# A change to a kernel

A Trainium2 kernel in raw Bass. Each change is traced through the code before it is run; then its result is given, and at the end why.

## The inputs

From the reference program:

~~~python
D_MODEL = 1024
BATCH = 1
SEQ = 256
DEPTH = 1
N_MEM = 256
MIX_WIDTH = D_MODEL
ML_HEADS = 4
ML_WIDTH = MIX_WIDTH // 2
ML_HEAD_DIM = ML_WIDTH // ML_HEADS
ML_CHUNK = 64
ML_CONV = 4
SWA_HEAD_DIM = 64
SWA_WIDTH = MIX_WIDTH - ML_WIDTH
SWA_HEADS = SWA_WIDTH // SWA_HEAD_DIM
SWA_KV_HEADS = SWA_HEADS // 4
SWA_GROUP = SWA_HEADS // SWA_KV_HEADS
SWA_KV_WIDTH = SWA_KV_HEADS * SWA_HEAD_DIM
WINDOW = 128
BLOCK = 128
REL_BUCKETS = 32
REL_MAX_DIST = 128
XA_HEADS = 4
XA_HEAD_DIM = D_MODEL // XA_HEADS
D_FF = 256 * ((8 * D_MODEL // 3 + 255) // 256)
FFN_CONV = 3
ALPHA = (2.0 * DEPTH) ** 0.25
BETA = (8.0 * DEPTH) ** -0.25
EPS = 1e-5
IN_SPLITS = (2 * ML_WIDTH, 3 * ML_WIDTH, 4 * ML_WIDTH, 4 * ML_WIDTH + ML_HEADS, 4 * ML_WIDTH + 2 * ML_HEADS, 4 * ML_WIDTH + 2 * ML_HEADS + SWA_WIDTH, 4 * ML_WIDTH + 2 * ML_HEADS + SWA_WIDTH + SWA_KV_WIDTH)
N_IN = IN_SPLITS[-1] + SWA_KV_WIDTH
f32 = jnp.float32
SC_WIDTH = D_MODEL // 4
SC_GROUPS = 4
SC_KERNEL = 3
def setup_inputs(seed=0):
    out = dict(first_inputs(seed))
    for name, value in second_inputs(seed + 1).items():
        if name != "x":
            out[name + "_2"] = value
    return out
def setup_inputs(seed=0):
    import zlib
    import numpy as np
    out = dict(_drawn_inputs(seed))
    spreads = {}
    factors = {'ml_conv_b': 8.0,
     'ml_i_bias': 42.468,
     'ml_norm_g': 4.99,
     'swa_sinks': 8.0,
     'ffn_conv_b': 5.156,
     'ssm_conv_b_2': 8.0,
     'ssm_d_2': 4.127,
     'ssm_norm_w_2': 5.217}
    for name, (base, spread) in spreads.items():
        noise = np.random.default_rng([zlib.crc32(name.encode()), seed]).standard_normal(out[name].shape)
        drawn = base * np.exp(spread * noise) if base else spread * noise
        out[name] = __import__('jax').numpy.asarray(drawn.astype(out[name].dtype))
    for name, factor in factors.items():
        out[name] = (out[name] * factor).astype(out[name].dtype)
    return out
~~~

## The kernel

This version passes the check below. Parts that the changes do not touch are left out, as marked.

~~~python
from contextlib import ExitStack
import numpy as np
import concourse.bass as bass
from concourse import mybir
F32 = mybir.dt.float32
F32R = mybir.dt.float32r
ALU = mybir.AluOpType
ACT = mybir.ActivationFunctionType
AX = mybir.AxisListType.X
T = 256
ALPHA = 2.0 ** 0.25
LN_EPS = 1e-5
RMS_EPS = 1e-6
BIG = 1e30
HALF = 4
NRAW = 6
NHL = 4
AHEAD = 2
VEC = {}
def _vec_layout():
    at = 0
    for name, n in (("ml_conv_w", 32), ("ml_conv_b", 8), ("ml_norm_g", 4), ("ln1_g", 8), ("ln1_b", 8),
                    ("ln2_g", 8), ("ln2_b", 8), ("ln3_g", 8), ("ln3_b", 8), ("ffn_conv_w", 132),
                    ("ffn_conv_b", 44), ("c", 8), ("mod_b", 48), ("g_pre_mix", 8), ("g_post_mix", 8),
                    ("g_pre_ffn", 8), ("g_post_ffn", 8), ("sc_conv_w", 6), ("ssm_conv_w", 24),
                    ("ssm_conv_b", 6), ("ssm_norm_w", 4), ("ssm_d", 4), ("sinks", 8), ("w_if", 64),
                    ("w_dt", 64), ("ib", 1), ("fb", 1), ("dtb", 1), ("alog", 1), ("rel", 8)):
        VEC[name] = at
        at += n
    return at
NV = _vec_layout()
CON = {"ident": 0, "mneg": 128, "mstrict": 256, "tri": 384, "ones": 512, "o1024": 640, "o128": 768,
       "o256": 896}
NC_ = 1024
class Queue:
    def __init__(self, sem):
        self.sem, self.n, self.todo, self.seen = sem, 0, [], {}
    def wait(self, *tokens):
        need = {}
        for t in tokens:
            if t is not None:
                k = id(t[0])
                if t[1] > self.seen.get(k, 0) and t[1] > need.get(k, (None, 0))[1]:
                    need[k] = t
        for k, (sem, v) in need.items():
            self.seen[k] = v
            self.todo.append(lambda e, s=sem, v=v: e.wait_ge(s, v))
    def do(self, fn, *tokens, inc=True):
        self.wait(*tokens)
        if not inc:
            self.todo.append(fn)
            return None
        self.n += 1
        self.todo.append(lambda e: fn(e).then_inc(self.sem, 1))
        return (self.sem, self.n)
    def now(self):
        return (self.sem, self.n)
class Bank:
    def __init__(self, ap):
        self.ap, self.free = ap, []
class Banks:
    def __init__(self, banks):
        self.banks, self.i = banks, 0
    def get(self):
        b = self.banks[self.i % len(self.banks)]
        self.i += 1
        return b
def build(nc, A, out):
    with ExitStack() as ctx:
        def sb(name, cols, dt=F32):
            return ctx.enter_context(nc.sbuf_tensor(name, [128, cols], dt))
        def sem(name):
            return ctx.enter_context(nc.semaphore(name))
        PE, AC, DV, SP, GP = (Queue(sem(n)) for n in ("s_pe", "s_act", "s_dve", "s_sp", "s_pool"))
        con = sb("con", NC_)
        vec = sb("vec", NV)
        raw = sb("raw", NRAW * 1024)
        hir = sb("hir", NHL * 1024, F32R)
        lor = sb("lor", NHL * 1024, F32R)
        X = sb("X", 2048)[:, :].rearrange("p (k t) -> p k t", t=T)
        INH = sb("INH", 2048, F32R)[:, :].rearrange("p (k t) -> p k t", t=T)
        INL = sb("INL", 2048, F32R)[:, :].rearrange("p (k t) -> p k t", t=T)
        HIH = sb("HIH", 22 * T, F32R)[:, :].rearrange("p (k t) -> p k t", t=T)
        HIL = sb("HIL", 22 * T, F32R)[:, :].rearrange("p (k t) -> p k t", t=T)
        SQ = sb("SQ", 1024)[:, :].rearrange("p (a n) -> p a n", a=2)
        st = sb("st", 4 * T)[:, :].rearrange("p (a t) -> p a t", t=T)
        FA_N = 58 * 256
        FA = sb("FA", FA_N)
        SMALL = sb("small", 448)
        MACC = sb("macc", 2048)
        bk = [Bank(ctx.enter_context(nc.psum_tensor(f"ps{i}", [128, 512], F32))[:, :]) for i in range(8)]
        lin, att = Banks(bk[0:3]), Banks(bk[3:8])
        ROWS = [SQ[:, i // 2, (i % 2) * T:(i % 2 + 1) * T] for i in range(4)] + [st[:, i, :] for i in range(3)]
        at = [0]
        def fa(blocks):
            v = FA[:, at[0] * 256:(at[0] + blocks) * 256]
            at[0] += blocks
            assert at[0] * 256 <= FA_N, at[0]
            return v
        def fat(blocks):
            return fa(blocks).rearrange("p (k t) -> p k t", t=T)
        def C(name, n=128, p=128):
            return con[0:p, CON[name]:CON[name] + n]
        def V(name, i=0, n=1, p=128):
            return vec[0:p, VEC[name] + i:VEC[name] + i + n]
        def act(o, i, f, *w, **kw):
            return AC.do(lambda e: e.activation(o, i, f, **kw), *w)
        def tt(o, a, b, op, *w):
            return DV.do(lambda e: e.tensor_tensor(o, a, b, op), *w)
        def ts(o, a, s1, s2, op0, op1, *w):
            if op1 is None:
                return DV.do(lambda e: e.tensor_scalar(o, a, s1, None, op0), *w)
            return DV.do(lambda e: e.tensor_scalar(o, a, s1, s2, op0, op1), *w)
        def stt(o, a, s, b, op0, op1, *w):
            return DV.do(lambda e: e.scalar_tensor_tensor(out=o, in0=a, scalar=s, in1=b, op0=op0, op1=op1), *w)
        def copy(o, i, *w):
            return DV.do(lambda e: e.tensor_copy(o, i), *w)
        def recip(o, i, *w):
            return DV.do(lambda e: e.reciprocal(o, i), *w)
        def rstd(o, v, eps, *w):
            t = ts(o, v, eps, None, ALU.add, None, *w)
            return t, recip(o, o, act(o, o, ACT.Sqrt, t))
        def mm(o, l, r, *w, start=True, stop=True, inc=False):
            return PE.do(lambda e: e.matmul(o, l, r, start=start, stop=stop, skip_group_check=True), *w, inc=inc)
        def tr(o, i, ident, *w, inc=False):
            return PE.do(lambda e: e.transpose(o, i, ident), *w, inc=inc)
        nsem = [0]
        def dma(o, i, *w, s=None, q=None):
            if s is None:
                nsem[0] += 1
                s = sem(f"s_d{nsem[0]}")
            q = q or SP
            q.wait(*w)
            q.todo.append(lambda e: e.dma_start(o, i).then_inc(s, 16))
            return (s, 16)
        t_con = dma(con[:, :], A["consts"])
        t_vec = dma(vec[:, :], A["vecs"])
        t_x = dma(X, A["xT"].rearrange("(k p) t -> p k t", p=128))
        plan = []
        mods = [(g, k) for g in range(6) for k in range(8)]
        def add_mod(n):
            for _ in range(n):
                if mods:
                    g, k = mods.pop(0)
                    plan.append((("mod", g, k), A["mod_w_2"][k * 128:(k + 1) * 128, g * 1024:(g + 1) * 1024], 0, None))
        def plain(w, c0, k0, n):
            return [(slice(0, 128), slice(0, n), slice(0, 256),
                     w[k0 * 128:(k0 + n) * 128, c0:c0 + 256].rearrange("(k p) c -> p k c", p=128))]
        def add(key, w, c0, kt, mod=0):
            for k0 in range(0, kt, HALF):
                n = min(HALF, kt - k0)
                plan.append(((key, k0), plain(w, c0, k0, n), n, True))
            add_mod(mod)
        def add2(key, w, c0, key1, w1, c1, kt=8, mod=0):
            for k0 in range(0, kt, HALF):
                plan.append(((key, k0), plain(w, c0, k0, HALF), HALF, True))
                plan.append(((key1, k0), plain(w1, c1, k0, HALF), HALF, True))
            add_mod(mod)
        w_in, w_out, w2 = A["w_in"], A["w_out"], A["w_in_2"]
# ... lines 160 to 164 left out
        for c in range(2):
            for k0 in (0, 4):
                parts = [(slice(0, 128), slice(0, 4), slice(128 * g, 128 * g + 128),
                          w_in[k0 * 128:(k0 + 4) * 128, 2056 + 256 * g + 128 * c:2056 + 256 * g + 128 * c + 128]
                          .rearrange("(k p) c -> p k c", p=128)) for g in range(2)]
                plan.append(((("sq", c), k0), parts, 4, "pairs"))
            add_mod(2)
        for c in range(2):
            add(("o", c), w_in, 1536 + 256 * c, 8, mod=2)
        for k0 in (0, 4):
            plan.append(((("mem", 0), k0), [(slice(0, 128), slice(0, 4), slice(0, 256),
                         A["memT"][k0 * 128:(k0 + 4) * 128, :].rearrange("(k p) t -> p k t", p=128))], 4, False))
        for c in range(8):
            add(("kv", c), A["xa_wkv"], 256 * c, 8, mod=1)
        for c in range(4):
            plan.append(((("wout", c), 0), plain(w_out, 256 * c, 0, 4), 4, True))
            parts = [(slice(64 * g, 64 * g + 64), slice(0, 4), slice(0, 256),
                      w_out[512 + 256 * g:768 + 256 * g, 256 * c:256 * c + 256]
                      .rearrange("(j p) c -> p j c", p=64)) for g in range(2)]
            plan.append(((("wout", c), 4), parts, 4, True))
            add_mod(2)
        add2(("xq", 0), A["xa_wq"], 0, ("xq", 1), A["xa_wq"], 256, mod=2)
# ... lines 187 to 198 left out
        P2 = {"scb": 0, "scc": 256, "scx": 512, "q": 768, "k": 1024, "v": 1280, "z0": 1536, "z1": 1792,
              "xs0": 2048, "xs1": 2304, "bc": 2560}
        assert not mods, mods
        add2(("q", 2), w2, P2["q"], ("k", 2), w2, P2["k"])
        for n in ("v", "xs0", "xs1", "bc", "scc", "scx", "scb", "z0", "z1"):
            add((n, 2), w2, P2[n], 8)
        for c in range(8):
            add(("gl", c), w2, 2824 + 256 * c, 8)
        for c in range(4):
            add(("gl", 8 + c), w2, 2824 + 2048 + 256 * c, 8)
            add(("ya", c), A["w_sc_out"], 256 * c, 2)
            add(("yb", c), A["w_sb_out"], 256 * c, 2)
            add(("yc", c), A["w_ssm_out"], 256 * c, 4)
        for c in range(4):
            add(("wo", c), A["w_o"], 256 * c, 8)
        for c in range(11):
            if c == 0:
                add2(("fi", 0), A["w_ffn_in"], 0, ("fi", 11), A["w_ffn_in"], 2816)
                continue
            add(("fi", c), A["w_ffn_in"], 256 * c, 8)
            add(("fi", 11 + c), A["w_ffn_in"], 2816 + 256 * c, 8)
        for c in range(4):
            add(("fo", c), A["w_ffn_out"], 256 * c, 22)
        rsem = [sem(f"s_r{i}") for i in range(NRAW)]
        rval = [0] * NRAW
        rfree = [[] for _ in range(NRAW)]
        hfree = [[] for _ in range(NHL)]
        where = {}
        loaded = [0]
        staged = [0]
        used = [0]
        nhl = [0]
        def rawv(s):
            return raw[:, s * 1024:(s + 1) * 1024].rearrange("p (k c) -> p k c", c=256)
        def hlv(tile, s):
            return tile[:, s * 1024:(s + 1) * 1024].rearrange("p (k c) -> p k c", c=256)
        MOD = SMALL[:, 168:424]
        SC = MOD[:, 64:72]
        GM = MOD[:, 72:104]
        t_sc = act(SC, V("c", n=8), ACT.Silu, t_vec)
        mfree = [[], []]
        t_md = []
        def mod_step(g, k, w, t):
            acc = MACC[:, (g % 2) * 1024:(g % 2) * 1024 + 1024]
            if k == 0:
                t = ts(acc, w, SC[:, 0:1], None, ALU.mult, None, t, t_sc, *mfree[g % 2])
            else:
                t = stt(acc, w, SC[:, k:k + 1], acc, ALU.mult, ALU.add, t, DV.now())
            if k == 7:
                b = att.get()
                PE.wait(t, t_con, *b.free)
                for j in range(8):
                    tm = mm(b.ap[:, j:j + 1], acc[:, j * 128:(j + 1) * 128], con[:, CON["ones"]:CON["ones"] + 1], inc=j == 7)
                mfree[g % 2] = [tm]
                tmd = tt(MOD[:, 8 * g:8 * g + 8], b.ap[:, 0:8], V("mod_b", 8 * g, 8), ALU.add, tm, t_vec)
                b.free = [tmd]
                t_md.append(tmd)
            return t
        def load():
            i = loaded[0]
            loaded[0] += 1
            s = i % NRAW
            if plan[i][3] is None:
                rval[s] += 16
                dma(raw[:, s * 1024:(s + 1) * 1024], plan[i][1], *rfree[s], s=rsem[s])
            for ps, ks, cs, src in plan[i][1] if plan[i][3] is not None else ():
                rval[s] += 16
                dma(rawv(s)[ps, ks, cs], src, *rfree[s], s=rsem[s])
            where[i] = (s, (rsem[s], rval[s]))
        def stage():
            i = staged[0]
            if i >= len(plan):
                return
            while loaded[0] <= min(i, len(plan) - 1):
                load()
            staged[0] += 1
            key, _, n, kind = plan[i]
            s, t = where[i]
            if kind is None:
                rfree[s] = [mod_step(key[1], key[2], raw[:, s * 1024:(s + 1) * 1024], t)]
                return
            src = rawv(s)[:, 0:n, :]
            if kind:
                h = nhl[0] % NHL
                nhl[0] += 1
                hi, lo, fr = hlv(hir, h)[:, 0:n, :], hlv(lor, h)[:, 0:n, :], hfree[h]
            else:
                h = None
                hi, lo, fr = HIH[:, key[1]:key[1] + n, :], HIL[:, key[1]:key[1] + n, :], []
            if kind == "pairs":
                for j in range(2):
                    sv = src.rearrange("p k (g j d) -> p k g j d", g=2, j=2)[:, :, :, j, :]
                    hv, lv = (x[:, :, 128 * j:128 * j + 128].rearrange("p k (g d) -> p k g d", g=2) for x in (hi, lo))
                    a = act(hv, sv, ACT.Copy, t, *fr)
                    b = tt(lv, sv, hv.bitcast(F32), ALU.subtract, t, a, *fr)
            else:
                a = act(hi, src, ACT.Copy, t, *fr)
                b = tt(lo, src, hi.bitcast(F32), ALU.subtract, t, a, *fr)
            rfree[s] = [a, b]
            where[i] = (h, a, b)
        def take(key, k0):
            while plan[used[0]][3] is None:
                used[0] += 1
            i = used[0]
            assert plan[i][0] == (key, k0), (plan[i][0], key, k0)
            used[0] += 1
            while staged[0] <= i:
                stage()
            n = sum(1 for p in plan[i + 1:staged[0]] if p[3] is not None)
            while n < AHEAD and staged[0] < len(plan):
                n += plan[staged[0]][3] is not None
                stage()
            return i
        def weights(key, k0):
            i = take(key, k0)
            h, a, b = where[i]
            return h, hlv(hir, h), hlv(lor, h), a, b
        class Inp:
            def __init__(self, hi, lo):
                self.hi, self.lo, self.tok, self.free = hi, lo, {}, []
            def put(self, k, n, src, *w):
                a = act(self.hi[:, k:k + n, :], src, ACT.Copy, *w, *self.free)
                b = tt(self.lo[:, k:k + n, :], src, self.hi[:, k:k + n, :].bitcast(F32), ALU.subtract,
                       a, *w, *self.free)
                for j in range(k, k + n):
                    self.tok[j] = (a, b)
                return b
        def three(o, lh, ll, rh, rl, start, stop):
            mm(o, lh, rh, start=start, stop=False)
            mm(o, lh, rl, start=False, stop=False)
            return PE.do(lambda e: e.matmul(o, ll, rh, start=False, stop=stop, skip_group_check=True), inc=stop)
        def linears(keys, kt, x, outs=None):
            bs = [lin.get() for _ in keys]
            default = lambda p: [(p[:, 0:256], "f", lambda w, k: w[:, k, 0:128]),
                                 (p[:, 256:512], "f", lambda w, k: w[:, k, 128:256])]
            oo = [(outs or default)(b.ap) for b in bs]
            first = [True] * len(keys)
            done = [None] * len(keys)
            for b in bs:
                PE.wait(*b.free)
            for k0 in range(0, kt, HALF):
                n = min(HALF, kt - k0)
                ws = []
                for key in keys:
                    ws.append(weights(key, k0))
                for k in range(n):
                    kk = k0 + k
                    last = kk == kt - 1
                    for c, (h, hi, lo, ta, tb) in enumerate(ws):
                        PE.wait(ta, tb, *x.tok[kk])
                        for o, kind, *rest in oo[c]:
                            if kind == "f":
                                cv = rest[0]
                                done[c] = three(o, cv(hi, k), cv(lo, k), x.hi[:, kk, :], x.lo[:, kk, :], first[c], last)
                            else:
                                tk = slice(rest[0] * 128, rest[0] * 128 + 128)
                                cv = rest[1]
                                done[c] = three(o, x.hi[:, kk, tk], x.lo[:, kk, tk], cv(hi, k), cv(lo, k), first[c], last)
                            first[c] = False
                        if k == n - 1:
                            if not last:
                                fn = PE.todo.pop()
                                hfree[h] = [PE.do(fn)]
                            else:
                                hfree[h] = [done[c]]
            return list(zip(bs, done))
        def linear(key, kt, x, outs=None):
            return linears([key], kt, x, outs)[0]
        def wide2(ap):
            return ap.rearrange("p (b t) -> p b t", t=T)
        ts_x = [(t_x,)] * 8
        xin = Inp(INH, INL)
        for k in range(0, 8, 4):
            xin.put(k, 4, X[:, k:k + 4, :], t_x)
        def conv2(o, ps, K, wname, bname, nb, i, *w):
            wv = lambda j, b: V(wname, j * nb + i + b)
            t = [None, None]
            for b in range(2):
                p = ps[:, b * T:(b + 1) * T]
                t[b] = act(o[:, b, :], p, ACT.Identity, *w, scale=wv(K - 1, b), bias=V(bname, i + b))
            t = [t[1], t[1]]
            for s in range(1, K):
                for b in range(2):
                    p = ps[:, b * T:(b + 1) * T]
                    t[b] = stt(o[:, b, s:T], p[:, 0:T - s], wv(K - 1 - s, b), o[:, b, s:T],
                               ALU.mult, ALU.add, t[b])
            return t
        KC = fat(8)
        VC = fa(8).rearrange("p (m c) -> p m c", m=2)
        base = at[0]
        QK = fat(8)
        VM = fa(4).rearrange("p (m c) -> p m c", m=2)
        OG = fat(4)
        SQT = fat(4)
        SKV = fat(2)
        SVT = SKV[:, 1, :].rearrange("p (m c) -> p m c", m=2)
        BI = fat(8)
        tmp0 = at[0]
        UC = SMALL[:, 0:8].rearrange("p (m h) -> p m h", m=2)
        g = lin.get()
        PE.wait(t_vec, t_x)
        for n in range(2):
            for k in range(8):
                tg = mm(g.ap[0:4, n * T:(n + 1) * T], vec[:, VEC["w_if"] + 8 * k + 4 * n:VEC["w_if"] + 8 * k + 4 * n + 4],
                        X[:, k, :], start=k == 0, stop=k == 7, inc=(n == 1 and k == 7))
        ig, fg, ab, ex, lf, Fc, U = (v[0:4, :] for v in ROWS)
        t1 = ts(ig, g.ap[0:4, 0:T], V("ib", p=4), None, ALU.add, None, tg, t_vec)
        t2 = ts(fg, g.ap[0:4, T:2 * T], V("fb", p=4), None, ALU.add, None)
        g.free = [t2]
# ... lines 408 to 417 left out
        def bias_table():
# ... lines 419 to 426 left out
            scr = nc.dram_tensor("toeplitz", [8, 128, 384], F32)
# ... lines 428 to 430 left out
            for h in range(8):
                src = bass.AP(tensor=sv.tensor, offset=h * 128 * 384 + 127, ap=[[383, 128], [1, 256]])
                ts_.append(dma(BI[:, h, :], src, t, q=GP))
            return ts_
        t_bi = bias_table()
# ... lines 436 to 451 left out
        b.free = [t_skv]
# ... lines 453 to 461 left out
        mix.free = [PE.now()]
# ... lines 463 to 468 left out
        def mem_kv():
            for c in range(4):
                b, t = linear(("kv", c), 8, mem)
                b.free = [act(KC[:, 2 * c:2 * c + 2, :], wide2(b.ap), ACT.Copy, t)]
                t_kc.append(b.free[0])
                yield
            for c in range(4):
                b, t = linear(("kv", 4 + c), 8, mem, lambda p: [
                    (p[:, 256 * m:256 * m + 256], "t", m, lambda w, k: w[:, k, :]) for m in range(2)])
                b.free = [act(VC[:, :, 256 * c:256 * c + 256], wide2(b.ap), ACT.Copy, t)]
                t_kc.append(b.free[0])
                yield
        at[0] = tmp0
        AR = fa(3).rearrange("p (h n) -> p h n", h=2)
        WW = fa(3).rearrange("p (h n) -> p h n", h=2)
        EM = fat(2)
        HH = fat(2)
        DN = fat(2)
        ml_end = at[0]
        def mlstm():
            b = att.get()
            PE.wait(t9, t_con, *b.free)
            for m in range(2):
                t = tr(b.ap[:, 4 * m:4 * m + 4], U[:, m * 128:m * 128 + 128], con[0:4, 0:4], inc=(m == 1))
            t_uc = copy(UC, b.ap[:, 0:8].rearrange("p (m h) -> p m h", m=2), t)
            b.free = [t_uc]
            fr = [*t_bi]
            for hp in range(2):
                h0 = 2 * hp
                bm, bf = att.get(), att.get()
                PE.wait(*bm.free, t10)
                for h in range(2):
                    tm = mm(bm.ap[:, h * T:(h + 1) * T], con[0:4, h0 + h:h0 + h + 1].to_broadcast([4, 128]), Mx, inc=h == 1)
                PE.wait(*bf.free, t_fm)
                for h in range(2):
                    tf = mm(bf.ap[:, h * T:(h + 1) * T], con[0:4, h0 + h:h0 + h + 1].to_broadcast([4, 128]), FM, inc=h == 1)
                m3 = wide2(bm.ap)
                mn = C("mneg").unsqueeze(1).to_broadcast([128, 2, 128])
                a1 = tt(AR[:, :, 0:128], m3[:, :, 0:128], mn, ALU.add, tm, *fr)
                a2 = tt(AR[:, :, 256:384], m3[:, :, 128:256], mn, ALU.add)
                a3 = copy(AR[:, :, 128:256], m3[:, :, 128:256])
                bm.free = [a3]
                t_em = act(EM, wide2(bf.ap), ACT.Exp, tf, *fr, scale=-1.0)
                bf.free = [t_em]
                tw = None
                for h in range(2):
                    act(WW[:, h, 0:256], AR[:, h, 0:256], ACT.Exp, a3, t_uc, *fr, scale=-1.0, bias=UC[:, 0, h0 + h:h0 + h + 1])
                    tw = act(WW[:, h, 256:384], AR[:, h, 256:384], ACT.Exp, scale=-1.0, bias=UC[:, 1, h0 + h:h0 + h + 1])
                yield
# ... lines 518 to 536 left out
                for h in range(2):
                    cs = slice((h0 + h) * 128, (h0 + h + 1) * 128)
                    mm(n3[:, h, :], VM[:, 0, cs], WW[:, h, 0:256], start=True, stop=False)
                    tn = mm(n3[:, h, 128:256], VM[:, 1, cs], WW[:, h, 256:384], start=False, stop=True, inc=h == 1)
                t = act(DN, d3, ACT.Abs, td, *fr)
                bd.free = [t]
                t = tt(DN, DN, EM, ALU.max, t, t_em)
# ... lines 544 to 551 left out
                bu.free = [tc]
                tq = act(DN, HH, ACT.Square, tc)
                yield
                bv = att.get()
                t = mm(bv.ap, C("o128"), DN.rearrange("p h t -> p (h t)"), tq, *bv.free, inc=True)
                t0, t = rstd(DN, wide2(bv.ap), LN_EPS, t)
                bv.free = [t0]
# ... lines 559 to 561 left out
                tp = mix.put(h0, 2, OG[:, h0:h0 + 2, :], to)
                fr = [tp, PE.now()]
                yield
        def swa():
            at[0] = tmp0
            LG = fa(6).rearrange("p (j n) -> p j n", j=4)
            PT = fa(6).rearrange("p (x j q) -> p x j q", x=3, j=4)
            SM = SMALL[:, 8:40]
            mx, nm, rs, es = (SM[:, 8 * i:8 * i + 8].rearrange("p (n j) -> p n j", n=2) for i in range(4))
            fr = [PE.now(), DV.now(), AC.now()]
            bo = [att.get(), att.get()]
            for gg in range(2):
                P = slice(64 * gg, 64 * gg + 64)
                ba, b0, b1 = bk[3 + (att.i) % 5], None, None
                b0 = att.get()
                if b0 in bo:
                    b0 = att.get()
                while b0 in bo:
                    b0 = att.get()
                PE.wait(*b0.free, t_sq, t_skv)
                for j in range(4):
                    t0 = mm(b0.ap[:, j * 128:(j + 1) * 128], SQT[P, j, 0:128], SKV[P, 0, 0:128], inc=j == 3)
                tl = stt(LG[:, :, 0:128], b0.ap.rearrange("p (j n) -> p j n", j=4), 0.125, BI[:, 4 * gg:4 * gg + 4, 128:256],
                         ALU.mult, ALU.add, t0, *t_bi, *fr)
                b0.free = [tl]
                for jj in range(2):
                    b1 = att.get()
                    while b1 in bo:
                        b1 = att.get()
                    PE.wait(*b1.free)
                    for j in range(2):
                        t1_ = mm(b1.ap[:, j * 256:(j + 1) * 256], SQT[P, 2 * jj + j, 128:256], SKV[P, 0, 0:256], inc=j == 1)
                    tl = stt(LG[:, 2 * jj:2 * jj + 2, 128:384], wide2(b1.ap), 0.125, BI[:, 4 * gg + 2 * jj:4 * gg + 2 * jj + 2, :],
                             ALU.mult, ALU.add, t1_)
                    b1.free = [tl]
                ta = DV.do(lambda e: e.tensor_reduce(mx[:, 0, :], LG[:, :, 0:128], AX, ALU.max), tl)
                ta = DV.do(lambda e: e.tensor_reduce(mx[:, 1, :], LG[:, :, 128:384], AX, ALU.max))
                sk = V("sinks", 4 * gg, 4)
                for n in range(2):
                    ta_ = tt(mx[:, n, :], mx[:, n, :], sk, ALU.max, ta)
                tn_ = ts(nm, mx, -1.0, None, ALU.mult, None, ta_)
                for n in range(2):
                    te = tt(es[:, n, :], sk, nm[:, n, :], ALU.add, tn_)
                for n in range(2):
                    for j in range(4):
                        v = LG[:, j, 0:128] if n == 0 else LG[:, j, 128:384]
                        tx = act(v, v, ACT.Exp, tn_, te, bias=nm[:, n, j:j + 1], accum_out=rs[:, n, j:j + 1])
                te = act(es, es, ACT.Exp)
                yield
                t = tt(rs, rs, es, ALU.add, tx, te)
                t = recip(rs, rs, t)
                for n in range(2):
                    for j in range(4):
                        v = LG[:, j, 0:128] if n == 0 else LG[:, j, 128:384]
                        tpr = ts(v, v, rs[:, n, j:j + 1], None, ALU.mult, None, t)
                yield
                for x in range(3):
                    bt = att.get()
                    while bt in bo:
                        bt = att.get()
                    PE.wait(*bt.free, tpr)
                    for j in range(4):
                        t = tr(bt.ap[:, j * 128:(j + 1) * 128], LG[:, j, x * 128:(x + 1) * 128], C("ident"), inc=j == 3)
                    tpt = act(PT[:, x, :, :], bt.ap.rearrange("p (j q) -> p j q", j=4), ACT.Copy, t, *fr)
                    bt.free = [tpt]
                yield
                PE.wait(tpt, *bo[0].free, *bo[1].free)
                mm(bo[0].ap[P, :], SVT[:, 0, P], PT[:, 0, :, :])
                mm(bo[1].ap[P, :], SVT[:, 0, P], PT[:, 1, :, :], start=True, stop=False)
                to = mm(bo[1].ap[P, :], SVT[:, 1, P], PT[:, 2, :, :], start=False, stop=True, inc=True)
                fr = [to, tpt]
            for n in range(2):
                tq = copy(SQT[:, :, n * 128:(n + 1) * 128], bo[n].ap.rearrange("p (j q) -> p j q", j=4), to)
                bo[n].free = [tq]
            mix.put(4, 4, SQT, tq)
            yield
        def interleave(main, filler):
            for _ in main:
                next(filler, None)
        fill = mem_kv()
        interleave(mlstm(), fill)
        interleave(swa(), fill)
        for _ in fill:
            pass
        ssum = [None]
        def resid(c, b, t, alpha=ALPHA):
            xc = X[:, 2 * c:2 * c + 2, :]
            t = stt(xc, xc, alpha, wide2(b.ap), ALU.mult, ALU.add, t, t_x)
            b.free = [t]
            return t
        sqf = [[], []]
        stb = {}
        def stats(c, src, t, mean):
            q = act(SQ[:, c % 2, :].rearrange("p (b t) -> p b t", t=T), src, ACT.Square, t, *sqf[c % 2])
            if c == 0:
                stb["b"] = att.get()
                PE.wait(t_con, *stb["b"].free)
            b = stb["b"].ap
            if mean:
                for j in range(2):
                    mm(b[:, 0:T], C("o1024"), src[:, j, :], t, start=c == 0 and j == 0, stop=c == 3 and j == 1)
            for j in range(2):
                tq = mm(b[:, T:2 * T], C("o1024"), SQ[:, c % 2, j * T:(j + 1) * T], q,
                        start=c == 0 and j == 0 and not mean, stop=c == 3 and j == 1, inc=j == 1)
            sqf[c % 2] = [tq]
            return tq
        def finish(mean, eps, t):
            b = stb["b"]
            if mean:
                a = copy(st[:, 0, :], b.ap[:, 0:T], t)
                a = tt(st[:, 2, :], st[:, 0, :], st[:, 0, :], ALU.mult, a)
                a = stt(st[:, 2, :], b.ap[:, T:2 * T], eps, st[:, 2, :], ALU.add, ALU.subtract, a)
                b.free = [a]
                a = ts(st[:, 2, :], st[:, 2, :], eps, None, ALU.max, None, a)
            else:
                a = ts(st[:, 2, :], b.ap[:, T:2 * T], eps, None, ALU.add, None, t)
                b.free = [a]
            return recip(st[:, 1, :], st[:, 2, :], act(st[:, 2, :], st[:, 2, :], ACT.Sqrt, a))
        def bc(i, n=2):
            return st[:, i, :].unsqueeze(1).to_broadcast([128, n, T])
        def scaled(c, dst, gcol, bcol, inp, a):
            for b_ in range(2):
                k = 2 * c + b_
                if inp is not None:
                    h = act(inp.hi[:, k, :], dst[:, b_, :], ACT.Identity, a, t_vec, *inp.free, scale=gcol(k), bias=bcol(k))
            for b_ in range(2):
                k = 2 * c + b_
                x = ts(dst[:, b_, :], dst[:, b_, :], gcol(k), bcol(k), ALU.mult, ALU.add, a, t_vec,
                       *([h] if inp is not None else []))
            return x, (h if inp is not None else None)
        def layer_norm(gn, bn, inp, t):
            t = finish(True, LN_EPS, t)
            out_ = []
            pend = []
            def low(c, x, h):
                xc = X[:, 2 * c:2 * c + 2, :]
                b = tt(inp.lo[:, 2 * c:2 * c + 2, :], xc, inp.hi[:, 2 * c:2 * c + 2, :].bitcast(F32), ALU.subtract,
                       x, h, *inp.free)
                for j in range(2 * c, 2 * c + 2):
                    inp.tok[j] = (h, b)
            for c in range(4):
                xc = X[:, 2 * c:2 * c + 2, :]
                a = tt(xc, xc, bc(0), ALU.subtract, t)
                a = tt(xc, xc, bc(1), ALU.mult, a)
                out_.append(a)
                for p in pend:
                    x, h = scaled(p, X[:, 2 * p:2 * p + 2, :], lambda k: V(gn, k), lambda k: V(bn, k), inp, out_[p])
                    if inp is not None:
                        low(p, x, h)
                pend = [c]
            x, h = scaled(3, X[:, 6:8, :], lambda k: V(gn, k), lambda k: V(bn, k), inp, out_[3])
            if inp is not None:
                low(3, x, h)
            return x
        for c in range(4):
            b, t = linear(("wout", c), 8, mix)
            t = resid(c, b, t)
            t = stats(c, X[:, 2 * c:2 * c + 2, :], t, True)
        x1 = Inp(INH, INL)
        x1.free = [PE.now()]
        layer_norm("ln1_g", "ln1_b", x1, t)
        at[0] = base
        QC = fat(8)
        PX = fa(4).rearrange("p (s n m) -> p s n m", s=2, n=2)
        PY = fa(4).rearrange("p (s m q) -> p s m q", s=2, m=2)
        SX = SMALL[:, 40:168]
        ph = [PE.now(), DV.now(), AC.now()]
        tqc = []
        two = linears([("xq", 0), ("xq", 1)], 8, x1)
        for c in range(4):
            b, t = two[c] if c < 2 else linear(("xq", c), 8, x1)
            tqc.append(copy(QC[:, 2 * c:2 * c + 2, :], wide2(b.ap), t, *ph))
            b.free = [tqc[-1]]
        oc = Inp(INH, INL)
        oc.free = [PE.now()]
        OCF = fat(8)
        def xattn():
            lg = {}
            pr = {}
            pf = [[], []]
            yf = [[], []]
            for i in range(6):
                if i < 4:
                    h = i
                    b = att.get()
                    PE.wait(*b.free, tqc[h], *t_kc)
                    for n in range(2):
                        for d in range(2):
                            t = mm(b.ap[:, n * T:(n + 1) * T], QC[:, 2 * h + d, n * 128:(n + 1) * 128], KC[:, 2 * h + d, :],
                                   start=d == 0, stop=d == 1, inc=(n == 1 and d == 1))
                    mxx, nmx, rsx = (SX[:, 32 * h + 2 * k:32 * h + 2 * k + 2] for k in range(3))
                    t = DV.do(lambda e, b=b, mxx=mxx: e.tensor_reduce(mxx, wide2(b.ap), AX, ALU.max), t, *ph)
# ... lines 754 to 762 left out
                if 1 <= i < 5:
# ... lines 764 to 766 left out
                    for m in range(2):
                        for n in range(2):
                            t = tr(b.ap[:, m * T + n * 128:m * T + n * 128 + 128], PX[:, h % 2, n, m * 128:m * 128 + 128],
                                   C("ident"), inc=(m == 1 and n == 1))
                    pf[h % 2] = [t]
                    pr[h] = act(PY[:, h % 2, :, :], wide2(b.ap), ACT.Copy, t, *yf[h % 2])
                    b.free = [pr[h]]
                if i >= 2:
# ... lines 775 to 777 left out
                    for d in range(2):
                        for m in range(2):
                            t = mm(b.ap[:, d * T:(d + 1) * T], VC[:, m, h * 256 + d * 128:h * 256 + d * 128 + 128],
                                   PY[:, h % 2, m, :], start=m == 0, stop=m == 1, inc=(d == 1 and m == 1))
                    yf[h % 2] = [t]
                    t = copy(OCF[:, 2 * h:2 * h + 2, :], wide2(b.ap), t, *ph)
# ... lines 784 to 793 left out
        x2.free = [PE.now()]
        layer_norm("ln2_g", "ln2_b", x2, t)
        at[0] = base
        NG = 3
        GA = [fat(2) for _ in range(NG)]
        GB = [fat(2) for _ in range(NG)]
        gfree = [[PE.now(), DV.now(), AC.now()] for _ in range(NG)]
        hid = Inp(HIH, HIL)
        hid.free = [PE.now()]
        two = linears([("up", 0), ("up", 11)], 8, x2)
        for c in range(11):
            s = c % NG
            b, t = linear(("up", c), 8, x2) if c else two[0]
            tc = conv2(GA[s], b.ap, 3, "ffn_conv_w", "ffn_conv_b", 44, 2 * c, t, *gfree[s])
            b.free = tc
            tgl = act(GA[s], GA[s], ACT.Gelu_apprx_tanh, *tc)
            b, t = linear(("up", 11 + c), 8, x2) if c else two[1]
            tc = conv2(GB[s], b.ap, 3, "ffn_conv_w", "ffn_conv_b", 44, 22 + 2 * c, t)
            b.free = tc
# ... lines 813 to 825 left out
        HB = fat(4)
# ... lines 827 to 835 left out
            def tail(c, a):
                hb = HB[:, 2 * (c % 2):2 * (c % 2) + 2, :]
                x, h = scaled(c, hb, gc, sc, inp, a)
                b = tt(inp.lo[:, 2 * c:2 * c + 2, :], hb, inp.hi[:, 2 * c:2 * c + 2, :].bitcast(F32), ALU.subtract, x, h,
                       *inp.free)
                hf[c % 2] = [b]
                for j in range(2 * c, 2 * c + 2):
                    inp.tok[j] = (h, b)
# ... lines 844 to 851 left out
        h1.free = [PE.now()]
        pre_norm(0, 0, h1, t_x3)
        at[0] = base2 = 0
        Z = fat(4)
        Q2, K2 = fat(2), fat(2)
        V2 = fa(2).rearrange("p (m c) -> p m c", m=2)
        XS = fat(4)
        BCT = fat(2)
        XD = fa(4).rearrange("p (m c) -> p m c", m=2)
        SCB, SCC = fat(2), fat(2)
# ... lines 862 to 872 left out
        bdt.free = [t]
# ... lines 874 to 889 left out
        DC = MOD[:, 128:160].rearrange("p (x m h) -> p x m h", x=2, m=2)
        b = att.get()
        PE.wait(*b.free, t_nac, t_dt)
        for x, src in enumerate((dt, nac)):
            for m in range(2):
                t = tr(b.ap[:, 16 * x + 8 * m:16 * x + 8 * m + 8], src[:, m * 128:(m + 1) * 128], con[0:8, 0:8], inc=(x == 1 and m == 1))
        t_dc = copy(MOD[:, 128:160], b.ap[:, 0:32], t)
        b.free = [t_dc]
        def ev(name, dst, func=None, got=None):
            b, t = got or linear((name, 2), 8, h1)
            if func is not None:
                t = act(dst, wide2(b.ap), func, t)
            else:
                t = copy(dst, wide2(b.ap), t)
            b.free = [t]
            return t
# ... lines 906 to 911 left out
        b.free = [t_v2]
        t_xs = []
        for i, (n, dst) in enumerate((("xs0", XS[:, 0:2, :]), ("xs1", XS[:, 2:4, :]), ("bc", BCT))):
            b, t = linear((n, 2), 8, h1)
            tc = conv2(dst, b.ap, 4, "ssm_conv_w", "ssm_conv_b", 6, 2 * i, t)
# ... lines 917 to 923 left out
        b.free = [t]
        b, t2_ = linear(("scx", 2), 8, h1)
        t = tt(SCC, SCC, wide2(b.ap), ALU.mult, t, t2_)
        b.free = [t]
# ... lines 928 to 936 left out
        b.free = [t]
# ... lines 938 to 941 left out
        GLS = fat(16)
        t_gl = {}
        def gates():
            for c in range(8):
                b, t = linear(("gl", c), 8, h1)
                t_gl[c] = act(GLS[:, 2 * c:2 * c + 2, :], wide2(b.ap), ACT.Sigmoid, t, *ph)
                b.free = [t_gl[c]]
                yield
        ZT = fa(3).rearrange("p (h n) -> p h n", h=2)
        LK = fa(3).rearrange("p (h n) -> p h n", h=2)
        LM = fa(3).rearrange("p (h n) -> p h n", h=2)
        tmp3 = at[0]
        def sbreak():
            fr = []
            ms = C("mstrict").unsqueeze(1).to_broadcast([128, 2, 128])
            for hp in range(2):
                b0 = [att.get(), att.get()]
                for h in range(2):
                    P = slice(64 * h, 64 * h + 64)
                    PE.wait(*b0[h].free, t_q2, t_k2)
                    mm(b0[h].ap[:, 0:256], K2[P, hp, 0:128], Q2[P, hp, :])
                    t = mm(b0[h].ap[:, 256:384], K2[P, hp, 128:256], Q2[P, hp, 128:256], inc=True)
                    tz = ts(ZT[:, h, :], b0[h].ap[:, 0:384], 0.125, None, ALU.mult, None, t, *fr)
                    b0[h].free = [tz]
                ta = act(LK, ZT, ACT.Abs, tz, *fr)
                t = act(LK, LK, ACT.Exp, ta, scale=-1.0)
                t = act(LK, LK, ACT.Ln, t, bias=1.0)
                t = stt(LK, ZT, 0.0, LK, ALU.max, ALU.add, t)
                tlm = ts(LM[:, :, 128:256], LK[:, :, 128:256], -1.0, None, ALU.mult, None, t, *fr)
                tlm = stt(LM[:, :, 0:128], LK[:, :, 0:128], -1.0, ms, ALU.mult, ALU.mult)
                tlm = stt(LM[:, :, 256:384], LK[:, :, 256:384], -1.0, ms, ALU.mult, ALU.mult)
# ... lines 973 to 991 left out
                for h in range(2):
                    P = slice(64 * h, 64 * h + 64)
# ... lines 994 to 998 left out
                yb.put(hp, 1, Q2[:, hp:hp + 1, :], t)
                fr = [t]
                yield
        def ssm():
            at[0] = tmp3
            ARs = fa(3).rearrange("p (h n) -> p h n", h=2)
            CBS = fa(2)[:, 0:384]
# ... lines 1006 to 1013 left out
            yield
            fr = []
            fc = []
            mn = C("mneg").unsqueeze(1).to_broadcast([128, 2, 128])
            for gi in range(2):
                P = slice(64 * gi, 64 * gi + 64)
# ... lines 1020 to 1025 left out
                for hp in range(2):
# ... lines 1027 to 1031 left out
                    m3 = wide2(b.ap)
                    tt(ARs[:, :, 0:128], m3[:, :, 0:128], mn, ALU.subtract, t, *fr)
                    tt(ARs[:, :, 256:384], m3[:, :, 128:256], mn, ALU.subtract)
                    t = copy(ARs[:, :, 128:256], m3[:, :, 128:256])
# ... lines 1036 to 1043 left out
                    for h in range(2):
# ... lines 1045 to 1047 left out
                        to_ = mm(bo.ap[P2_, 128:256], XD[:, 1, cs], ARs[:, h, 256:384], start=False, stop=True, inc=h == 1)
                    fr = [to_]
                    kb = h0 // 2
                    t = stt(XS[:, kb, :], XS[:, kb, :], V("ssm_d", kb), bo.ap[:, 0:256], ALU.mult, ALU.add, to_)
# ... lines 1052 to 1055 left out
                y2 = XS[:, 2 * gi:2 * gi + 2, :]
                tq = act(Z[:, 2 * gi:2 * gi + 2, :], y2, ACT.Square, t)
                yield
                b = att.get()
                PE.wait(*b.free, tq)
                for k in range(2):
                    t = mm(b.ap[:, 0:256], C("o256"), Z[:, 2 * gi + k, :], start=k == 0, stop=k == 1, inc=k == 1)
# ... lines 1063 to 1075 left out
        SGC = fat(2)
        TM = fat(2)
# ... lines 1078 to 1096 left out
        MO = fat(8)
        mof = [PE.now(), DV.now(), AC.now()]
        def post(key, kt, inp, gi, waits, last):
            for c in range(4):
                b, t = linear((key, c), kt, inp)
# ... lines 1102 to 1106 left out
            for c in range(4):
# ... lines 1108 to 1112 left out
                outs.append(a2)
                if last:
                    outs[-1] = dma(out.rearrange("(k p) t -> p k t", p=128)[:, 2 * c:2 * c + 2, :], X[:, 2 * c:2 * c + 2, :], a2)
            return outs
        o = post("wo", 8, mg, 16, mof, False)
        h2 = Inp(INH, INL)
        h2.free = [PE.now()]
        HB = MO[:, 0:4, :]
# ... lines 1121 to 1123 left out
        GT = [fat(2) for _ in range(NG)]
        UP = [fat(2) for _ in range(NG)]
        gfree = [[DV.now(), AC.now()] for _ in range(NG)]
        hd = Inp(HIH, HIL)
        hd.free = [PE.now()]
        two = linears([("fi", 0), ("fi", 11)], 8, h2)
        for c in range(11):
            s = c % NG
            b, t = linear(("fi", c), 8, h2) if c else two[0]
            tg = act(GT[s], wide2(b.ap), ACT.Silu, t, *gfree[s])
            b.free = [tg]
            b, t = linear(("fi", 11 + c), 8, h2) if c else two[1]
            t = tt(GT[s], GT[s], wide2(b.ap), ALU.mult, t, tg)
            b.free = [t]
# ... lines 1138 to 1140 left out
        SP.wait(*o)
        assert used[0] == len(plan)
        block = ctx.enter_context(nc.Block())
        @block.sync
        def _(e):
            for f in SP.todo:
                f(e)
        @block.tensor
        def _(e):
            for f in PE.todo:
                f(e)
        @block.gpsimd
        def _(e):
            for f in GP.todo:
                f(e)
        @block.scalar
        def _(e):
            for f in AC.todo:
                f(e)
        @block.vector
        def _(e):
            for f in DV.todo:
                f(e)
def _consts():
    c = np.zeros((128, NC_), np.float32)
    i = np.arange(128)
    c[:, 0:128] = np.eye(128)
    c[:, 128:256] = np.where(i[None, :] < i[:, None], BIG, 0.0)
    c[:, 256:384] = i[None, :] > i[:, None]
    c[:, 384:512] = i[:, None] > i[None, :]
    c[:, 512:640] = 1.0
    c[:, 640:768] = 1.0 / 1024
    c[:, 768:896] = 1.0 / 128
    c[:, 896:1024] = 1.0 / 256
    return c
def _buckets():
    c = np.zeros((40, 384), np.float32)
    d = 255 - np.arange(384)
    n = np.maximum(d, 0)
    nf = np.maximum(n, 1).astype(np.float32)
    large = 16 + (np.log(nf / np.float32(16)) / np.float32(np.log(8.0)) * np.float32(16)).astype(np.int32)
    bucket = np.where(n < 16, n, np.minimum(large, 31))
    ok = (d >= 0) & (d < 128)
    c[0:32] = (bucket[None, :] == np.arange(32)[:, None]) & ok[None, :]
    c[32:40] = np.where(ok, 0.0, -BIG)[None, :]
    return c
def _vecs(a):
    v = np.zeros((128, NV), np.float32)
    def cols(name, x):
        x = np.asarray(x).reshape(-1, 128).T
        v[:, VEC[name]:VEC[name] + x.shape[1]] = x
# ... lines 1192 to 1210 left out
def kernel(**inputs):
# ... lines 1212 to 1223 left out
    aps = {k: nc.dram_tensor(f"in_{k}", v.shape, mybir.dt.from_np(v.dtype), kind="ExternalInput").ap()
           for k, v in arrays.items()}
    out = nc.dram_tensor("out_T", (1024, 256), F32, kind="ExternalOutput").ap()
# ... lines 1227 to 1230 left out
~~~

## The check

Each version is built for the chip and then run in the instruction-level simulator with its race detector on. The run must end, and the outputs must be finite and agree with the reference within bounds. A version can fail by a data race, a semaphore race, a deadlock, NaN or inf, wrong values, a read of memory that it has not written, or a refusal by the build. The simulator fills memory that was never written with NaN and refuses most reads of bytes that still belong to an earlier tile.

## Change 1, to the kernel above

~~~diff
--- before.py
+++ after.py
@@ -15,7 +15,7 @@
 HALF = 4
 NRAW = 6
 NHL = 4
-AHEAD = 2
+AHEAD = 3
 VEC = {}
 def _vec_layout():
     at = 0
@@ -651,19 +651,32 @@
             return t
         sqf = [[], []]
         stb = {}
+        XS_SUM = st[:, 0:2, :]
         def stats(c, src, t, mean):
-            q = act(SQ[:, c % 2, :].rearrange("p (b t) -> p b t", t=T), src, ACT.Square, t, *sqf[c % 2])
+            q = act(SQ[:, int(c > 0), :].rearrange("p (b t) -> p b t", t=T), src, ACT.Square, t, *sqf[int(c > 0)])
             if c == 0:
                 stb["b"] = att.get()
-                PE.wait(t_con, *stb["b"].free)
+                stb["q"], stb["m"] = q, t
+                return q
             b = stb["b"].ap
+            if c < 3:
+                stb["q"] = tt(SQ[:, 0, :], SQ[:, 0, :], SQ[:, 1, :], ALU.add, q, stb["q"])
+                sqf[1] = [stb["q"]]
+                if mean:
+                    prev = X[:, 0:2, :] if c == 1 else XS_SUM
+                    stb["m"] = tt(XS_SUM, prev, src, ALU.add, t, stb["m"])
+                return stb["q"]
+            PE.wait(t_con, *stb["b"].free)
             if mean:
+                for i, part in enumerate((XS_SUM, src)):
+                    for j in range(2):
+                        tm = mm(b[:, 0:T], C("o1024"), part[:, j, :], t if i else stb["m"], start=i == 0 and j == 0,
+                                stop=i == 1 and j == 1, inc=i == 0 and j == 1)
+            for i in range(2):
                 for j in range(2):
-                    mm(b[:, 0:T], C("o1024"), src[:, j, :], t, start=c == 0 and j == 0, stop=c == 3 and j == 1)
-            for j in range(2):
-                tq = mm(b[:, T:2 * T], C("o1024"), SQ[:, c % 2, j * T:(j + 1) * T], q,
-                        start=c == 0 and j == 0 and not mean, stop=c == 3 and j == 1, inc=j == 1)
-            sqf[c % 2] = [tq]
+                    tq = mm(b[:, T:2 * T], C("o1024"), SQ[:, i, j * T:(j + 1) * T], q if i else stb["q"],
+                            start=i == 0 and j == 0 and not mean, stop=i == 1 and j == 1, inc=i == 1 and j == 1)
+            sqf[0] = sqf[1] = [tq]
             return tq
         def finish(mean, eps, t):
             b = stb["b"]
~~~

### Trace

**Step 1. Hunks in order.**
- `AHEAD = 3` raises how far `take` stages weight chunks. It touches `hir`, `lor` (`NHL = 4` slots), `raw` (`NRAW = 6` slots), `hfree`, `rfree`, `rsem`.
- `XS_SUM = st[:, 0:2, :]` names two of the four 256-column rows of `st` for running sums of `src`.
- `stats` now squares chunk 0 into `SQ[:, 0]` and chunks 1 to 3 into `SQ[:, 1]`, and sums the first three on the vector engine. It issues matmuls only at c = 3, into the bank taken at c = 0. `sqf`, `stb["q"]` and `stb["m"]` carry the tokens.

**Step 2. How many slots staging covers.** `take` sets `i = used[0]`, stages through i, counts non-mod entries in `plan[i + 1:staged[0]]`, and calls `stage()` until the count reaches `AHEAD`. With 3, entries i, i+1, i+2, i+3 are staged when `take` returns for i (mod entries not counted). `stage` assigns `h = nhl[0] % NHL` per weight chunk, so those four hold slots s, s+1, s+2, s+3: all four.

Single-key `linear`: suppose chunk i is in slot 0. `weights` returns, the matmuls of chunk i are put on PE, and at `k == n - 1` the code sets `hfree[h] = [PE.do(fn)]` or `[done[c]]`. Only then is chunk i+1 taken, which stages i+4 into slot 0 with `fr = hfree[0]`, the fresh token. The scalar-engine copy and the vector-engine subtract both receive `*fr`. So the single-key path is ordered, with no spare slot.

**Step 3. Does the two-key path also update `hfree` in time?** In `linears` the calls are

`for key in keys:` / `ws.append(weights(key, k0))`

and both run before any matmul of that `k0`. Take the printed call `linears([("fi", 0), ("fi", 11)], 8, h2)`. The plan, from `add2`, is: a = (fi 0, 0), b = (fi 11, 0), c = (fi 0, 4), d = (fi 11, 4), then e = (fi 1, 0) from `add`. No mods remain there (`assert not mods`), and every kind is True.

- Let a have slot s. `weights` for a: a through d are staged, in s, s+1, s+2, s+3.
- `weights` for b: `plan[i + 1:staged[0]]` holds c and d, so n = 2. Since 2 < 3, `stage()` runs for e. Its `h` is (s+4) % 4 = s, the slot of a.
- `fr` is `hfree[s]`, which still holds the token of the chunk before a in that slot. No matmul of a is on PE's list yet, so no token for it exists.

With the old `AHEAD = 2`, b's take found c staged and staged d only: four slots a to d, no reuse. The change moves this from exactly four to five.

**Step 4. Does anything else order the write of e after the matmuls of a?** The scalar-engine write is `a = act(hi, src, ACT.Copy, t, *fr)`. Its waits are `t` (the DMA into e's raw slot) and the old `fr`. The DMA waits on `rfree`, tokens of the conversion that last read that raw slot six plan entries earlier, on the scalar and vector engines. Neither involves PE's reads of a.

In the other direction PE waits `PE.wait(ta, tb, *x.tok[kk])`, where `ta, tb` are a's own tokens, returned before e was staged. PE is not made to wait for e's copy before it reads slot s, nor is e's copy made to wait for PE. The engines run their own instruction streams and synchronize only by semaphores, as the Trainium skill's architecture page states. So e's write to `hir` slot s and the matmul reads of a are unordered. `lor` has the same fault: the subtract waits on `t`, e's copy and the old `fr` only.

Could a later wait rescue it? `hfree[s]` is set after a's matmuls are queued, but e's instructions are already appended with their waits, so it protects only the chunk after e.

**Step 5. Where is it met first?** The first printed pair is `linears([("xq", 0), ("xq", 1)], 8, x1)`. Its plan opens xq0/0, xq1/0, xq0/4, xq1/4, then two mods that the count skips. The entries following are in lines 187 to 198, left out, but `linear(("xq", c), 8, x1)` for c = 2 follows in use order and `take` asserts plan order, so the next chunk is a converted weight. At the second `weights` call it lands in the slot of xq0/0. The same shape recurs at `up`, and at `fi` in full print. Any earlier pair would lie in omitted lines.

**Step 6. Raw slots.** Do more staged chunks overrun the six raw slots? `load` is called only from `stage` up to i, and each reuse waits `*rfree[s]`, set when that entry was staged, which precedes it in the plan. Closed.

**Step 7. `SQ` accumulation in `stats`.** c = 0 writes `SQ[:, 0]`. c = 1 writes `SQ[:, 1]`, then `tt(SQ[:, 0, :], ...)` waits on q and `stb["q"]`. c = 2's square waits `sqf[1]`, the c = 1 add. c = 3's square waits the c = 2 add. PE waits `stb["q"]` for i = 0 and q for i = 1. The next round waits `sqf[0]` and `sqf[1]`, the final matmul token. Operands are fp32 SBUF, and shapes are [128, 512] throughout. Closed.

**Step 8. `XS_SUM` against other users of `st`.** At c = 1 it is X chunks 0 plus 1, written whole before c = 2 reads it, with `stb["m"]` as wait. `ROWS` rows `lf`, `Fc`, `U` share `st`. The printed `U` transposes precede the `wout` matmuls on PE, and the c = 1 add waits on such a matmul through `resid`; readers in omitted lines cannot be checked. `finish` writes `st[:, 0, :]` after waiting on the last statistics matmul, which follows the `XS_SUM` reads on PE. `MATMUL`s complete in program order, per the Trainium skill's tensor-engine page. No fault is visible.

**Step 9. The statistics bank.** It is obtained at c = 0, but `b.free` is waited on only at c = 3. Can the rotation return it meanwhile? `att` has five banks; the printed takers during `wout` are `mod_step` at k = 7, with eight mods added across `wout`, so far fewer than five calls. In the mean case, only the first matmul into the bank has `start`; the sums of squares then find clear bits in their columns and overwrite, then accumulate. Without mean, `start` falls on the first square matmul. Sound.

**Step 10. Weighing.** The new statistics code holds up in print. The staging distance does not: two chunks are held at once in the pair calls, so three ahead of the second needs five slots where there are four. The unordered pair exists on every schedule, since it is a missing wait rather than a chance timing. Wrong values could follow too, should the scalar engine run early, but the race is there regardless and the detector should report it. No cycle of waits appears, since e waits only on older events. The forecast is a data race on `hir`/`lor`, first expected at the `xq` pair.

Verdict before the run: it fails with a data race (chance of passing: 4 in 100).

### Result

The version failed with a data race.

~~~text
RaceCondition: Single-core race (core 0)
WRITE(hir) without proper synchronization with prior op READ(hir) which is PE instruction #1267, but this WRITE is only synchronized with PE instructions through #1265.
Prior Instruction I-2322 :  PE Matmult out=[dt.float32@ps0_set:[[512, 128], [1, 256]]] in=[dt.float32r@INL_set:[[2048, 128], [1, 256]], dt.float32r@hir_set+2048:[[4096, 128], [1, 128]]] start_tensor_calc=False stop_tensor_calc=False tile_size=(128, 128) tile_position=(0, 0) 
Current Instruction I-8303 : ACT Activation wait:S[s_r3]>=256 out=[dt.float32r@hir_set+2048:[[4096, 128], [1, 1024]]] in=[dt.float32@raw_set+3072:[[6144, 128], [1, 1024]], 0, 1, 0] func=ActivationFunctionType.Copy  update:S[s_act]++1
~~~

## Trying a fix

Step 3 found this fault: slot 2 of `hir` (`hir_set+2048`) is rewritten from raw slot 3 (`s_r3`>=256) under a wait reaching PE #1265, while the read is #1267. A pair's second key must stage one chunk fewer, since `NHL` is 4.

~~~diff
--- before.py
+++ after.py
@@ -297,5 +297,5 @@
             rfree[s] = [a, b]
             where[i] = (h, a, b)
-        def take(key, k0):
+        def take(key, k0, ahead=AHEAD):
             while plan[used[0]][3] is None:
                 used[0] += 1
@@ -306,10 +306,10 @@
                 stage()
             n = sum(1 for p in plan[i + 1:staged[0]] if p[3] is not None)
-            while n < AHEAD and staged[0] < len(plan):
+            while n < ahead and staged[0] < len(plan):
                 n += plan[staged[0]][3] is not None
                 stage()
             return i
-        def weights(key, k0):
-            i = take(key, k0)
+        def weights(key, k0, ahead=AHEAD):
+            i = take(key, k0, ahead)
             h, a, b = where[i]
             return h, hlv(hir, h), hlv(lor, h), a, b
@@ -340,6 +340,6 @@
                 n = min(HALF, kt - k0)
                 ws = []
-                for key in keys:
-                    ws.append(weights(key, k0))
+                for j, key in enumerate(keys):
+                    ws.append(weights(key, k0, AHEAD - j))
                 for k in range(n):
                     kk = k0 + k
~~~

The first key stages a to d, and the second now asks for two ahead, already staged, so four slots suffice and e waits for the fresh `hfree`. Single calls keep three ahead. No memory is added. What remains is that earlier staging moves `mod_step` calls at k = 7, which take an `att` bank, possibly one `swa` holds in `bo`, and that a left-out caller may hold two chunks by another route. Both seem unlikely. Chance of passing: 83 in 100.

The patched version passed the check.

The pass confirms that the missing order between slot reuse and PE's reads was the fault. The patched version was not run on a chip. The patch cures it: the second key stops at `AHEAD - 1`, and single calls keep three ahead. It gives up the third chunk of lookahead at that second take. The forecast's worry about `bo` did not show, but `mod_step` still takes an `att` bank without excluding `bo`. The word "unlikely" about left-out callers was a guess.

## Why change 1 failed

The rule comes from the code: the write of a chunk into a `hir`/`lor` slot must be ordered after the matmuls that read the slot's latest contents, and `hfree[h]` carries the token for that. The old distance, `AHEAD = 2`, protected the pair calls, because the second take stopped at d.

A chip is exposed too: the Trainium skill's architecture page calls unsynchronized concurrent access to one memory a real hazard, and weights could change under the matmul.

The trace in hindsight. Step 3 decided it, by counting the slots at the second take, and step 4 showed that no other wait helps. Both hold.

Step 5's place, the `xq` pair, fits the message but is not proved by it, since the message names no key and the entries after the pair and any earlier pair are left out. Step 8 rested on omitted readers of `ROWS`. The patched version keeps `AHEAD = 3` and the new `stats`, so in the simulator the single-key path of step 2 and the doubts of steps 6 to 9 raise no failure. No second fault showed.

To carry over. When a prefetch distance is raised, count the slots at the call that takes several chunks before issuing any reader, and check that the free token awaited belongs to the slot's latest contents.
